# A change to a kernel

A Trainium2 kernel in raw Bass. Each change is traced through the code before it is run; then its result is given, and at the end why.

## The inputs

From the reference program:

~~~python
D_MODEL = 1024
BATCH = 1
SEQ = 512
DEPTH = 1
MIX_WIDTH = D_MODEL
DA_HEADS = 4
DA_QK_DIM = 64
DA_V_DIM = 2 * DA_QK_DIM
DA_WIDTH = DA_HEADS * DA_V_DIM
RET_HEADS = 4
RET_QK_DIM = 64
RET_V_DIM = 2 * RET_QK_DIM
RET_WIDTH = RET_HEADS * RET_V_DIM
Q_BLOCK = 128
RET_CHUNK = 128
EPS = 1e-6
DA_Q_COLS = DA_HEADS * 2 * DA_QK_DIM
DA_K_COLS = DA_HEADS * 2 * DA_QK_DIM
DA_V_COLS = DA_WIDTH
DA_G_COLS = DA_WIDTH
RET_Q_COLS = RET_HEADS * RET_QK_DIM
RET_K_COLS = RET_HEADS * RET_QK_DIM
RET_V_COLS = RET_WIDTH
RET_G_COLS = RET_WIDTH
IN_WIDTH = DA_Q_COLS + DA_K_COLS + DA_V_COLS + DA_G_COLS + RET_Q_COLS + RET_K_COLS + RET_V_COLS + RET_G_COLS
CONV_WIDTH = D_MODEL
CONV_K = 3
N_Q_HEADS = 16
N_KV_HEADS = 4
HEAD_DIM = 64
ATTN_WIDTH = N_Q_HEADS * HEAD_DIM
KV_WIDTH = N_KV_HEADS * HEAD_DIM
WINDOW = 128
BLOCK = 128
N_BRANCHES = 2
NEG_INF = -1e30
IN_COLS = sum(IN_SIZES)
SPLIT_POINTS = tuple(int(c) for c in np.cumsum(IN_SIZES)[:-1])
_drawn_inputs = setup_inputs
def setup_inputs(seed=0):
    out = dict(first_inputs(seed))
    for name, value in second_inputs(seed + 1).items():
        if name != "x":
            out[name + "_2"] = value
    return out
def setup_inputs(seed=0):
    import zlib
    import numpy as np
    out = dict(_drawn_inputs(seed))
    spreads = {}
    factors = {'norm_w': 3.102,
     'q_norm_w': 8.0,
     'k_norm_w': 8.0,
     'lambda_q1': 64.0,
     'lambda_q2': 3.71,
     'lambda_k2': 5.695,
     'subln_w': 8.0,
     'q_norm_g_2': 39.417,
     'k_norm_g_2': 33.595,
     'sinks_2': 64.0,
     'gate_b_2': 64.0,
     'norm_g_2': 3.589}
    for name, (base, spread) in spreads.items():
        noise = np.random.default_rng([zlib.crc32(name.encode()), seed]).standard_normal(out[name].shape)
        drawn = base * np.exp(spread * noise) if base else spread * noise
        out[name] = __import__('jax').numpy.asarray(drawn.astype(out[name].dtype))
    for name, factor in factors.items():
        out[name] = (out[name] * factor).astype(out[name].dtype)
    return out
~~~

## The kernel

This version passes the check below. Parts that the changes do not touch are left out, as marked.

~~~python
from contextlib import ExitStack
import concourse.bass as bass
from concourse import mybir
F32 = mybir.dt.float32
F32R = mybir.dt.float32r
I32 = mybir.dt.int32
ALU = mybir.AluOpType
ACT = mybir.ActivationFunctionType
AXX = mybir.AxisListType.X
P = 128
S = 512
ST = S // P
D = 1024
KC = D // P
EPS = 1e-6
LAMBDA_INIT = 0.8 - 0.6
HD = 64
QK_SCALE = HD ** -0.5
DA_HEADS = 4
RET_HEADS = 4
KV_HEADS = 4
GROUP = 4
TAB = (2 * ST - 1) * P
CENTRE = (ST - 1) * P
BIG = 1e30
R_GATE = 3 * KC
R_KW = R_GATE + 2 * KC
ROWS = R_KW + 5
SLOTS = 4
SPLIT_AHEAD = 2
RSQRT_SEED = 0x5F3759DF
NAT, TRA = "natural", "transposed"
(U_K, U_Q, U_V, U_RQK, U_RV, U_GA, U_GR, U_O0, U_O1, U_KV, U_Q20, U_Q21, U_Z0, U_Z1) = range(14)
U_CONV = 14
U_GATE_A = U_CONV + KC
U_GATE_B = U_GATE_A + KC // 2
U_OUT = U_GATE_B + KC // 2
UNITS = U_OUT + 2
PIECES = 4 * UNITS
# ... lines 40 to 58 left out
UNIT = [unit_columns(u) for u in range(UNITS)]
NATURAL_BEFORE = [sum(UNIT[v][0] == NAT for v in range(u)) for u in range(UNITS)]
DA_STEPS = DA_HEADS * ST
WIN_STEPS = ST * KV_HEADS
DA_FIRST = 4 * U_RQK
RET_FIRST = DA_STEPS + 6
WIN_FIRST = 4 * U_Z0 + 5
XS_HOOKS = (9, 10, 11, 12, 13, 14, 20, 21)
TURNS = [("KT", U_Q, 0), ("QT", U_V, 0), ("KT2", U_Q20, 0), ("QT2", U_Q21, 0), ("QT2", U_Z0, 4)]
def steps_after(n, half):
    out = []
    i = 2 * n + half
    if 0 <= i < 4:
        out.append(("XT", 4 + i))
    i = 2 * (n - 4 * U_O1 - 1) + half
    if 0 <= i < 4:
        out.append(("XT", KC + i))
    i = 2 * (n - 4 * U_KV) + half - 1
    if 0 <= i < 4:
        out.append(("XT", KC + 4 + i))
    for b, unit in enumerate((U_K, U_KV)):
        i = 2 * (n - 4 * unit) + half
        if i == 4:
            out.append(("RS_X", b))
        if i == 6:
            out.append(("RS_ROW", b))
    if (n, half) == (2, 1):
        out.append(("ROWS", 0))
    i = 2 * (n - 4 * U_GA) + half
    if 2 <= i < 2 + 2 * KC and i % 2 == 0:
        out.append(("GATE", i // 2 - 1))
    for kind, unit, first in TURNS:
        j = 2 * (n - 4 * unit) + half - (4 if kind == "QT" else 3)
        if 0 <= j < 4:
            out.append((kind, first + j))
    i = 2 * (n - 4 * U_KV) + half
    if i in XS_HOOKS:
        out.append(("XS", XS_HOOKS.index(i)))
    if (n, half) == (3, 0):
        out.append(("DECAYS", 0))
    g = 2 * (n - DA_FIRST) + half
    if 3 <= g < DA_STEPS + 3:
        out.append(("AV", g - 3))
    if 2 <= g < DA_STEPS + 2:
        out.append(("TW", g - 2))
    if 0 <= g < DA_STEPS:
        out.append(("S", g))
# ... lines 106 to 117 left out
    h, odd = divmod(g - RET_FIRST, 2)
    if not odd:
        if 0 <= h < RET_HEADS:
            out += [("KV", h), ("RS", h)]
        if 1 <= h < RET_HEADS + 1:
            out.append(("RA", h - 1))
    finals = {20: 0, 21: 1, 23: 2, 25: 3, 27: 4, 29: 5, 31: 6, 34: 7}
    if g in finals:
        out.append(("F", finals[g]))
    if odd and 1 <= h < RET_HEADS + 1:
        out.append(("RB", h - 1))
    k, phase = divmod(2 * (n - WIN_FIRST) + half, 3)
    if phase == 0:
# ... lines 131 to 145 left out
def tiles_wait(n, half):
    k, phase = divmod(2 * (n - WIN_FIRST) + half, 3)
    return half == 1 and 0 <= k < WIN_STEPS + 2 and phase in (0, 1)
STEPS = {(n, half): steps_after(n, half) for n in range(PIECES) for half in range(2)}
BANK_T_USERS = ("KT", "QT", "TW", "F", "KT2", "QT2", "TP")
T_USE = {}
# ... lines 152 to 156 left out
def tiles_done(n, half):
    u, q = divmod(n, 4)
    if UNIT[u][0] == TRA:
        return [(u, q)] if half == 1 else []
    return [(u, 2 * half), (u, 2 * half + 1)] if q == 3 else []
def build(nc, a):
    with ExitStack() as ctx:
        def sb(name, shape, dt=F32, stack=ctx):
            return stack.enter_context(nc.sbuf_tensor(name, shape, dt))
        def sem(name):
            return ctx.enter_context(nc.semaphore(name))
# ... lines 168 to 174 left out
        ident = sb("ident", [P, P])
        mask = sb("mask", [P, 2 * P])
        own = sb("own", [P, P])
        cols = sb("cols", [P, ROWS])
        norm_cols = sb("norm_cols", [P, 2 * KC])
        qws = sb("qws", [P, 1]); q2ws = sb("q2ws", [P, 1]); sub_s = sb("sub_s", [P, 1])
        lam_s = sb("lam_s", [P, 2]); lam_e = sb("lam_e", [P, 2]); neg_lam = sb("neg_lam", [P, 1])
        lam_j = sb("lam_j", [P, HD])
        dec = sb("dec", [P, 8]); dec_a = sb("dec_a", [P, 8]); dec_e = sb("dec_e", [P, 8])
# ... lines 184 to 198 left out
        kw, qw, k2w, q2w, sub_w = (cols[:, r:r + 1] for r in range(R_KW, ROWS))
        start = ExitStack()
        x_in = sb("x_in", [P, ST, D], stack=start)
        sq_x = sb("sq_x", [P, ST, D], stack=start)
        norm_rows = sb("norm_rows", [2 * KC, P], stack=start)
        rows = sb("rows", [ROWS, P], stack=start); lam_v = sb("lam_v", [P, 4, HD], stack=start)
# ... lines 205 to 216 left out
        prob = sb("prob", [P, 2, 2, S], stack=one)
# ... lines 218 to 221 left out
        sq = sb("sq", [P, S], stack=one)
# ... lines 223 to 236 left out
        stage = prob[:].rearrange("p a b s -> p (a b) s")
# ... lines 238 to 270 left out
        def q2(h):
            if h < 8:
                return q2_stack[:, h, :].rearrange("p (s q) -> p s q", s=ST)
            return (yc_hi if h < 12 else yc_lo)[:, 2:2 + ST, (h % 4) * P:(h % 4 + 1) * P]
        def halves(c):
            return (slice(0, HD), slice(HD, P))[::1 - 2 * c]
        stage2 = prob2[:].rearrange("p a b s -> p (a b s)").rearrange("p (t s) -> p t s", t=4)
        proj = ctx.enter_context(nc.psum_tensor("proj", [P, SLOTS, S], F32))
        score = ctx.enter_context(nc.psum_tensor("score", [P, 2, S], F32))
        bank_t = ctx.enter_context(nc.psum_tensor("bank_t", [P, S], F32))
        bank_o = ctx.enter_context(nc.psum_tensor("bank_o", [P, S], F32))
        def o2_heads(rows_, odd):
            return bank_o[rows_, :].rearrange("p (c odd q) -> p c odd q", c=2, odd=2)[:, :, odd, :]
        x_landed = [sem(f"x_landed{s}") for s in range(ST)]
# ... lines 285 to 287 left out
        rows_turned = sem("rows_turned")
        raw_landed = [sem(f"raw_landed{i}") for i in range(SLOTS)]
        hi_done = sem("hi_done")
        w_split = sem("w_split")
        piece_done = sem("piece_done")
        natural_done = sem("natural_done")
        evacuated = [sem(f"evacuated{b}") for b in range(SLOTS)]
        xt_done = sem("xt_done")
        xt_hi_done = sem("xt_hi_done")
        xt_split = sem("xt_split")
# ... lines 298 to 300 left out
        rs_done = sem("rs_done")
        diag_done = sem("diag_done"); rs_turned = sem("rs_turned"); rs_row_done = sem("rs_row_done")
        xt_scaled = sem("xt_scaled")
        dec_abs = sem("dec_abs"); dec_exp = sem("dec_exp")
        lam_sum = sem("lam_sum"); lam_exp = sem("lam_exp")
        weights_ready = sem("weights_ready")
# ... lines 307 to 333 left out
        def wait_tile(eng, u, j):
            if UNIT[u][0] == NAT and j < 3:
                eng.wait_ge(natural_done, 3 * NATURAL_BEFORE[u] + j + 1)
            else:
                eng.wait_ge(piece_done, 4 * u + j + 1)
        def wait_evacuated(eng, u, j):
            eng.wait_ge(evacuated[j], u + 1)
        def bank(u, j):
            return proj[:, j, :]
        turn_banks = [bank_t, bank_o]
        xt_banks = [score[:, 0, :], score[:, 1, :], bank_o[:], bank_t[:]]
        N_PARAMS = 18
        block = ctx.enter_context(nc.Block())
        @block.sync
        def _(sp):
            def load_piece(n):
                u, q = divmod(n, 4)
                kind, cols = UNIT[u]
                if kind == NAT:
                    w, c = cols[0]
                    src = a[w][0, 256 * q:256 * q + 256, c:c + 512].rearrange("(k p) c -> p k c", p=P)
                    dst = w_raw[:, n % SLOTS, :].rearrange("p (k c) -> p k c", k=2)
                else:
                    w, c = cols[q]
                    src = a[w][0, :, c:c + P].rearrange("(k p) c -> p k c", p=P)
                    dst = w_raw[:, n % SLOTS, :].rearrange("p (k c) -> p k c", k=KC)
                sp.dma_start(dst, src).then_inc(raw_landed[n % SLOTS], 16)
            for s in range(ST):
                sp.dma_start(x_in[:, s, :], a["x"][0, s * P:(s + 1) * P, :]).then_inc(x_landed[s], 16)
                if s == 1:
                    load_piece(0)
            def load_parameters():
                sp.dma_start(rows[0:R_GATE, :], a["conv_w_2"][0].rearrange("k (t p) -> (k t) p", p=P)).then_inc(params, 16)
                sp.dma_start(rows[R_GATE:R_KW, :], a["gate_b_2"].rearrange("o (t p) -> (o t) p", p=P)).then_inc(params, 16)
                for i, w in enumerate(("k_norm_w", "q_norm_w", "k_norm_g_2", "q_norm_g_2")):
                    for h in range(2):
                        sp.dma_start(rows[R_KW + i:R_KW + i + 1, h * HD:(h + 1) * HD], a[w]).then_inc(params, 16)
                sp.dma_start(rows[ROWS - 1:ROWS, :], a["subln_w"]).then_inc(params, 16)
                for i, w in enumerate(("lambda_q1", "lambda_q2", "lambda_k1", "lambda_k2")):
                    sp.dma_start(lam_v[:, i, :], a[w][0, :].partition_broadcast(P)).then_inc(params, 16)
                for i, w in enumerate(("ret_decay_fwd", "ret_decay_bwd")):
                    sp.dma_start(dec[:, 4 * i:4 * i + 4], a[w][0, :].partition_broadcast(P)).then_inc(params, 16)
                sp.dma_start(sink[:], a["sinks_2"][0, :].partition_broadcast(P)).then_inc(params, 16)
            for n in range(1, PIECES):
                if n == SLOTS:
                    load_parameters()
                if n >= SLOTS:
                    sp.wait_ge(piece_done, n - SLOTS + 1)
                load_piece(n)
            for h in range(2):
                for s in range(ST):
                    wait_evacuated(sp, U_OUT + h, s)
                    sp.dma_start(a["out"][0, s * P:(s + 1) * P, h * 512:(h + 1) * 512],
                                 x1[:, s, h * 512:(h + 1) * 512]).then_inc(out_written, 16)
            sp.wait_ge(out_written, 16 * 2 * ST)
        @block.gpsimd
        def _(pool):
            pool.memset(ident[:], 0.0).then_inc(pool_chain, 1)
            pool.wait_ge(pool_chain, 1)
            pool.affine_select(out=ident[:], in_=ident[:], compare_op=ALU.not_equal, fill=1.0, base=0,
                               pattern=[[-1, P]], channel_multiplier=1).then_inc(setup, 1)
            pool.iota(table[:, 0, :].bitcast(I32), pattern=[[1, TAB]], base=-CENTRE, channel_multiplier=-1).then_inc(setup, 1)
            pool.memset(mask[:], 0.0).then_inc(pool_chain, 1)
            pool.wait_ge(pool_chain, 2)
            pool.affine_select(out=mask[:], in_=mask[:], compare_op=ALU.is_ge, fill=BIG, base=P,
                               pattern=[[-1, 2 * P]], channel_multiplier=1).then_inc(pool_chain, 1)
            pool.wait_ge(pool_chain, 3)
            pool.affine_select(out=mask[:], in_=mask[:], compare_op=ALU.is_ge, fill=BIG, base=-1,
                               pattern=[[1, 2 * P]], channel_multiplier=-1).then_inc(pool_chain, 1)
            pool.memset(own[:], 1.0).then_inc(pool_chain, 1)
            pool.wait_ge(pool_chain, 5)
            pool.affine_select(out=own[:], in_=own[:], compare_op=ALU.is_ge, fill=0.0, base=0,
                               pattern=[[1, P]], channel_multiplier=-1).then_inc(setup_mask, 1)
            for n in range(PIECES):
                slot = n % SLOTS
                pool.wait_ge(raw_landed[slot], 16 * (n // SLOTS) + 16)
                if n >= SLOTS:
                    pool.wait_ge(piece_done, n - SLOTS + 1)
                pool.tensor_scalar(w_hi[:, slot, :], w_raw[:, slot, :], 1.0, 1.0, ALU.mult, ALU.mult).then_inc(hi_done, 1)
        @block.scalar
        def _(act):
# ... lines 415 to 417 left out
            def done(ins):
                chain[0] += 1
                ins.then_inc(act_chain, 1)
                act.wait_ge(act_chain, chain[0])
            def take_xt(m):
                b, c = divmod(m, KC)
                act.wait_ge(xt_done, m + 1)
                if m == KC + 4:
                    act.wait_ge(ssq_done, 3 * ST)
                act.activation(x_raw[b][0][:, c, :], xt_banks[c % 4], ACT.Copy, scale=norm_cols[:, m:m + 1]).then_inc(xt_hi_done, 1)
            def row_squares(s):
                act.wait_ge(x_landed[s], 16)
                act.activation(sq_x[:, s, :], x_in[:, s, :], ACT.Square, accum_out=ssq[:, s:s + 1]).then_inc(ssq_done, 1)
            row_squares(0)
            row_squares(1)
            act.wait_ge(norms_ready, 1)
            for c in range(4):
                take_xt(c)
            row_squares(2)
            row_squares(3)
            squares = [0]
            def square(dst, src):
                if squares[0]:
                    act.wait_ge(sq_used, squares[0])
                act.activation(dst, src, ACT.Square).then_inc(sq_done, 1)
                squares[0] += 1
            def distance_table(h):
                act.activation(table[:, h % 2, :], diff[:], ACT.Abs, scale=2.0 ** (-8.0 * (h + 1) / DA_HEADS)).then_inc(distance_done, 1)
            last_tanh = ()
            def take_low(m):
                act.wait_ge(av2_done, m + 1)
                if m:
                    act.wait_ge(o2_gated, m)
                for odd in range(2):
                    act.activation(o2_sum[odd * HD:(odd + 1) * HD, :, :], o2_heads(slice(HD, P), odd), ACT.Copy).then_inc(o2_low, 1)
            def take_retention(m):
                act.wait_ge(rt_done, m + 1)
                if m == 6:
                    act.wait_ge(av_done, DA_STEPS)
                dst = rkT[:, m, :] if m < 2 else q_decT[:, m - 2, :] if m < 6 else rqT[:, m - 6, :]
                act.activation(dst, score[:, m % 2, :], ACT.Copy).then_inc(rt_free, 1)
            for n in range(PIECES):
                for half in range(2):
# ... lines 461 to 463 left out
                    for u, j in tiles_done(n, half):
# ... lines 465 to 468 left out
                        wait_tile(act, u, j)
                        b = bank(u, j)
                        if u in (U_K, U_Q):
                            if u == U_Q:
                                act.wait_ge(heads_done, ST)
                            act.wait_ge(rs_done, 1)
                            act.activation(stage[:, j, :], b, ACT.Copy, scale=rs_x[:, 0, j:j + 1]).then_inc(evacuated[j], 1)
                            if u == U_K:
                                wait_evacuated(act, u, j)
                                square(sq[:], stage[:, j, :])
                        elif u == U_V:
                            act.wait_ge(t_done, T_USE[("KT", 3)] + 1)
                            act.activation(va[:, j, :], b, ACT.Copy, scale=rs_x[:, 0, j:j + 1]).then_inc(evacuated[j], 1)
                        elif u == U_RQK:
                            act.wait_ge(t_done, T_USE[("KT", 3)] + 1)
                            act.activation(rqk[:, j, 0:256], b[:, 0:256], ACT.Copy, scale=rs_x[:, 0, j:j + 1])
# ... lines 485 to 524 left out
                            last_tanh = (u, j)
                            if u < U_GATE_A:
                                act.activation(th2[:], b, ACT.Tanh, scale=0.5).then_inc(th_done, 1)
                            else:
                                t = 2 * ((u - U_GATE_A) % (KC // 2)) + j // 2 + (KC if u >= U_GATE_B else 0)
                                act.activation(th2[:], b, ACT.Tanh, bias=half_b[:, t:t + 1], scale=0.5).then_inc(evacuated[j], 1)
                    if (n, half) == (4 * U_Q + 3, 1):
                        for j in range(ST):
                            wait_evacuated(act, U_Q, j)
                            square(sq[:], stage[:, j, :])
                    for kind, m in STEPS[(n, half)]:
                        if kind == "XT":
                            take_xt(m)
                        elif kind == "RS_ROW":
                            act.wait_ge(rs_turned, m + 1)
                            act.activation(rs_row[m], bank_o[:], ACT.Copy).then_inc(rs_row_done, 1)
                        elif kind == "ROWS":
                            act.wait_ge(dec_abs, 1)
                            act.activation(dec_e[:], dec_a[:], ACT.Exp, scale=-1.0).then_inc(dec_exp, 1)
                            act.wait_ge(lam_sum, 1)
                            act.activation(lam_e[:], lam_s[:], ACT.Exp).then_inc(lam_exp, 1)
                        elif kind == "KT":
                            if m == 0:
                                act.wait_ge(weights_ready, 1)
                            act.wait_ge(t_done, T_USE[(kind, m)] + 1)
                            for mp in range(2):
# ... lines 551 to 554 left out
                        elif kind == "QT":
                            act.wait_ge(t_done, T_USE[(kind, m)] + 1)
                            for mp in range(2):
                                here, _ = halves(mp)
                                act.activation(q_stack[here, 2 * m + mp, :], bank_t[here, :], ACT.Copy, scale=qws[here, :]).then_inc(qk_hi_done, 1)
                        elif kind == "TW":
                            act.wait_ge(t_done, T_USE[(kind, m)] + 1)
                            if m >= 2:
                                act.wait_ge(av_done, m - 1)
                            act.activation(wT[:, m % 2, :], bank_t[:], ACT.Copy).then_inc(t_free, 1)
                        elif kind == "S":
                            act.wait_ge(neg_max, m + 1)
# ... lines 567 to 587 left out
                        elif kind == "KT2":
                            act.wait_ge(t_done, T_USE[(kind, m)] + 1)
                            act.activation(k2_hi[:, m, :], bank_t[:], ACT.Copy, scale=k2w).then_inc(qk2_hi_done, 1)
                        elif kind == "QT2":
                            act.wait_ge(t_done, T_USE[(kind, m)] + 1)
# ... lines 593 to 611 left out
                        elif kind == "TP":
                            tiles = 1 if m < KV_HEADS else 2
                            act.wait_ge(pT_done, m + 1)
                            if m:
                                act.wait_ge(av2_done, m)
                            act.activation(pT_hi[:, 0:tiles, :, :], pT[:, 0:tiles, :, :], ACT.Copy).then_inc(pT_hi_done, 1)
                    if (n, half) == (4 * U_V, 0):
                        act.wait_ge(diff_done, 1)
                        act.wait_ge(rs_turned, 1)
                        distance_table(0)
                        distance_table(1)
                    if (n, half) == (4 * U_RQK, 0):
                        act.wait_ge(decay_arg, 1)
# ... lines 625 to 630 left out
        def _(dve):
            chain = [0]
            def done(ins):
                chain[0] += 1
                ins.then_inc(dve_chain, 1)
                dve.wait_ge(dve_chain, chain[0])
            def rsqrt(n, width):
                v, y, t = rs_v[:, 0:n], rs_y[:, 0:n], rs_t[:, 0:n]
                done(dve.tensor_scalar(v, v, 1.0 / width, EPS, ALU.mult, ALU.add))
                done(dve.tensor_scalar(t.bitcast(I32), v.bitcast(I32), 1, None, ALU.logical_shift_right))
                done(dve.tensor_scalar(y.bitcast(I32), t.bitcast(I32), -1.0, float(RSQRT_SEED), ALU.mult, ALU.add))
                for _ in range(3):
                    done(dve.scalar_tensor_tensor(out=t, in0=y, scalar=-0.5, in1=y, op0=ALU.mult, op1=ALU.mult))
                    done(dve.tensor_tensor(t, t, v, ALU.mult))
                    done(dve.scalar_tensor_tensor(out=y, in0=t, scalar=1.5, in1=y, op0=ALU.add, op1=ALU.mult))
            def take_xt_low(m):
                b, c = divmod(m, KC)
                dve.wait_ge(xt_hi_done, m + 1)
                dve.scalar_tensor_tensor(out=x_raw[b][1][:, c, :], in0=xt_banks[c % 4], scalar=norm_cols[:, m:m + 1],
                                         in1=x_raw[b][0][:, c, :].bitcast(F32), op0=ALU.mult, op1=ALU.subtract).then_inc(xt_split, 1)
            def split_piece(n):
                slot = n % SLOTS
                dve.wait_ge(hi_done, n + 1)
                dve.tensor_tensor(w_lo[:, slot, :], w_raw[:, slot, :], w_hi[:, slot, :].bitcast(F32),
                                  ALU.subtract).then_inc(w_split, 1)
            dve.wait_ge(norms_turned, 1)
            dve.tensor_copy(norm_cols[:], bank_t[:, 0:2 * KC]).then_inc(norms_ready, 1)
            dve.wait_ge(norms_ready, 1)
            split_piece(0)
            for c in range(4):
                take_xt_low(c)
            split_piece(1)
            def prepare_parameters():
                dve.wait_ge(params, 16 * N_PARAMS)
                done(dve.tensor_scalar(dec_a[:], dec[:], -1.0, None, ALU.mult))
                dve.tensor_tensor(dec_a[:], dec_a[:], dec[:], ALU.max).then_inc(dec_abs, 1)
                dve.wait_ge(rows_turned, 1)
                done(dve.tensor_copy(cols[:], bank_t[:, 0:ROWS]))
                done(dve.tensor_tensor_reduce(lam_j[:], lam_v[:, 0, :], lam_v[:, 2, :], 1.0, 0.0, ALU.mult, ALU.add, lam_s[:, 0:1]))
                dve.tensor_tensor_reduce(lam_j[:], lam_v[:, 1, :], lam_v[:, 3, :], 1.0, 0.0, ALU.mult, ALU.add,
                                         lam_s[:, 1:2]).then_inc(lam_sum, 1)
                dve.tensor_scalar(q2ws[:], q2w, QK_SCALE, None, ALU.mult)
                dve.tensor_scalar(sub_s[:], sub_w, 1.0 - LAMBDA_INIT, 0.5, ALU.mult, ALU.mult)
                dve.tensor_scalar(neg_sink[:], sink[:], -1.0, None, ALU.mult)
                dve.tensor_scalar(half_b[:], gate_b, 0.5, None, ALU.mult)
                dve.tensor_scalar(qws[:], qw, QK_SCALE, None, ALU.mult).then_inc(weights_ready, 1)
                dve.wait_ge(dec_exp, 1)
                done(dve.tensor_scalar(dec_z[:], dec_e[:], 2.0, None, ALU.add))
                done(dve.reciprocal(dec_z[:], dec_z[:]))
                done(dve.tensor_tensor(dec_z[:], dec_z[:], dec_e[:], ALU.mult))
                done(dve.tensor_tensor(dec_q[:], dec_z[:], dec_z[:], ALU.mult))
                done(dve.tensor_scalar(dec_p[:], dec_q[:], 1.0 / 17, None, ALU.mult))
                for k in range(15, 2, -2):
                    done(dve.scalar_tensor_tensor(out=dec_p[:], in0=dec_p[:], scalar=1.0 / k, in1=dec_q[:], op0=ALU.add, op1=ALU.mult))
                done(dve.scalar_tensor_tensor(out=dec_p[:], in0=dec_p[:], scalar=1.0, in1=dec_z[:], op0=ALU.add, op1=ALU.mult))
                done(dve.tensor_scalar(dec_p[:], dec_p[:], 2.0, None, ALU.mult))
                done(dve.scalar_tensor_tensor(out=log_g[:], in0=dec[:], scalar=0.0, in1=dec_p[:], op0=ALU.min, op1=ALU.subtract))
                done(dve.tensor_scalar(neg_log_b[:], log_g[:, 4:8], -1.0, None, ALU.mult))
                dve.wait_ge(lam_exp, 1)
                done(dve.scalar_tensor_tensor(out=neg_lam[:], in0=lam_e[:, 1:2], scalar=LAMBDA_INIT, in1=lam_e[:, 0:1],
                                              op0=ALU.subtract, op1=ALU.subtract))
                dve.wait_ge(setup, 2)
                dve.tensor_copy(diff[:], table[:, 0, :].bitcast(I32)).then_inc(diff_done, 1)
            def prepare_decays():
                dve.wait_ge(diff_done, 1)
                minus_p = diff[:, CENTRE:CENTRE + 1]
                for k, (sign, steps) in enumerate(((-1.0, 1.0), (1.0, P), (1.0, P - 1.0), (-1.0, 0.0))):
                    dve.tensor_scalar(steps_to[:, k:k + 1], minus_p, sign, float(steps), ALU.mult, ALU.add).then_inc(dve_chain, 1)
                    chain[0] += 1
                dve.wait_ge(dve_chain, chain[0])
                for k in range(4):
                    dve.tensor_scalar(ret_c[:, k, :], log_g[:, 4 * (k % 2):4 * (k % 2) + 4], steps_to[:, k:k + 1], None, ALU.mult)
                dve.tensor_scalar(ret_c[:, 4:6, :], log_g[:].rearrange("p (c h) -> p c h", c=2), float(P), None, ALU.mult)
                near = diff[:, CENTRE:CENTRE + P]
                for h in range(RET_HEADS):
                    done(dve.tensor_scalar(dmat[:, h, :], near, neg_log_b[:, h:h + 1], None, ALU.mult))
                    last = dve.scalar_tensor_tensor(out=dmat[:, h, :], in0=near, scalar=log_g[:, h:h + 1], in1=dmat[:, h, :],
                                                    op0=ALU.mult, op1=ALU.min)
                last.then_inc(decay_arg, 1)
            sums = [0]
            def head_sums(dst, buf, heads):
                sums[0] += 1
                dve.wait_ge(sq_done, sums[0])
                dve.tensor_reduce(dst, buf.rearrange("p (h d) -> p h d", h=heads), AXX, ALU.add).then_inc(sq_used, 1)
# ... lines 715 to 803 left out
            def take_steps(n, half):
                for kind, m in STEPS[(n, half)]:
                    if kind == "XT":
                        take_xt_low(m)
                    elif kind == "RS_X":
# ... lines 809 to 814 left out
                        if m == 0:
                            dve.tensor_scalar(rs_k[:], rs_y[:, 0:ST], QK_SCALE, None, ALU.mult)
                        dve.tensor_copy(rs_x[:, m, :], rs_y[:, 0:ST]).then_inc(rs_done, 1)
                        dve.memset(ones[m], 1.0)
                        dve.tensor_tensor(diag[m].rearrange("p (s r) -> p s r", s=ST), ident[:].unsqueeze(1).broadcast_to([P, ST, P]),
                                          rs_y[:, 0:ST].unsqueeze(2).broadcast_to([P, ST, P]), ALU.mult).then_inc(diag_done, 1)
                        dve.wait_ge(diag_done, m + 1)
                    elif kind == "ROWS":
                        prepare_parameters()
                    elif kind == "DECAYS":
                        prepare_decays()
                    elif kind in ("KT", "QT"):
                        for mp in range(2):
                            here, there = halves(mp)
                            dve.wait_ge(qk_hi_done, 2 * T_USE[(kind, m)] + mp + 1)
                            dst, high, scale = (k_lo2, k_hi2, kw) if kind == "KT" else (q_stack, q_stack, qws)
                            b = turn_banks[m % 2 if kind == "KT" else 0]
                            for r in ((here, there) if kind == "KT" else (there,)):
# ... lines 833 to 859 left out
                    elif kind == "S":
# ... lines 861 to 867 left out
                        for mp in range(2):
                            dve.tensor_tensor_reduce(prob[:, sl, mp, :], score[:, mp, :], table[:, h % 2, CENTRE - i * P:CENTRE - i * P + S],
                                                     1.0, -3e38, ALU.subtract, ALU.max, mx[:, sl, mp:mp + 1]).then_inc(score_read, 1)
                        dve.wait_ge(score_read, 2 * m + 2)
                        dve.tensor_scalar(neg_mx[:, sl, :], mx[:, sl, :], -1.0, None, ALU.mult).then_inc(neg_max, 1)
                    elif kind == "W":
                        sl = m % 2
# ... lines 875 to 981 left out
                    elif kind == "AG":
# ... lines 983 to 985 left out
                        for odd in range(2):
                            r = slice(odd * HD, (odd + 1) * HD)
                            dve.wait_ge(o2_low, 2 * m + odd + 1)
                            dve.tensor_tensor(o2_sum[r, :, :], o2_heads(slice(0, HD), odd), o2_sum[r, :, :], ALU.add).then_inc(o2_summed, 1)
                        dve.wait_ge(o2_summed, 2 * m + 2)
                        g2 = gT2[:, 2 * j:2 * j + 2, i * P:(i + 1) * P]
                        dve.scalar_tensor_tensor(out=g2, in0=o2_sum[:], scalar=0.5, in1=g2, op0=ALU.mult, op1=ALU.mult).then_inc(o2_gated, 1)
                    elif kind == "OS":
                        dve.wait_ge(o2_gated, WIN_STEPS)
                        done(dve.tensor_copy(o2_hi[:, m, :], gT2[:, m, :]))
                        dve.tensor_tensor(o2_lo[:, m, :], gT2[:, m, :], o2_hi[:, m, :].bitcast(F32), ALU.subtract).then_inc(o2_split, 1)
            for n in range(PIECES):
                if n + SPLIT_AHEAD < PIECES:
                    split_piece(n + SPLIT_AHEAD)
                for half in range(2):
                    if n < WIN_FIRST:
                        take_tiles(n, half)
                    take_steps(n, half)
                    if half == 0 and tiles_wait(n - 1, 1):
                        take_tiles(n - 1, 1)
                    if n >= WIN_FIRST and not tiles_wait(n, half):
                        take_tiles(n, half)
        @block.tensor
        def _(pe):
            def products(out, left, right, first, last):
                pe.matmul(out, left[0], right[0], start=first, stop=False)
                pe.matmul(out, left[0], right[1], start=False, stop=False)
                return pe.matmul(out, left[1], right[0], start=False, stop=last)
            def transposes(step, sources, outs):
                if step[0] == "TP" and step[1]:
                    pe.wait_ge(pT_done, step[1])
                elif step[0] == "KT":
                    if step[1] >= 2:
                        pe.wait_ge(t_free, T_USE[step] - 1)
                elif T_USE[step]:
                    pe.wait_ge(t_free, T_USE[step])
                for src, dst in zip(sources, outs):
                    last = pe.transpose(dst, src, ident[:])
                last.then_inc(t_done, 1)
            def quarters(t):
                return [t[:, c * P:(c + 1) * P] for c in range(4)]
            def step(kind, m):
                if kind == "XT":
                    b, c = divmod(m, KC)
                    if b:
                        for s in range(ST):
                            wait_evacuated(pe, U_O0 + c // 4, s)
                    if c >= 4:
                        pe.wait_ge(xt_split, m - 3)
                    for src, dst in zip([x_rows[b][:, s, c * P:(c + 1) * P] for s in range(ST)], quarters(xt_banks[c % 4])):
                        last = pe.transpose(dst, src, ident[:])
                    last.then_inc(xt_done, 1)
                elif kind == "RS_ROW":
                    pe.wait_ge(diag_done, m + 1)
                    pe.wait_ge(xt_split, KC * m + KC - 1)
                    pe.matmul(bank_o[:], ones[m], diag[m], start=True, stop=True).then_inc(rs_turned, 1)
                elif kind == "ROWS":
                    pe.wait_ge(params, 16 * N_PARAMS)
                    pe.wait_ge(xt_split, KC)
                    pe.transpose(bank_t[:, 0:ROWS], rows[:], ident[0:ROWS, 0:ROWS]).then_inc(rows_turned, 1)
                elif kind in ("KT", "QT"):
                    pe.wait_ge(heads_done, ST if kind == "KT" else 2 * ST)
                    src = k_heads if kind == "KT" else stage
                    transposes((kind, m), [src[:, s, m * P:(m + 1) * P] for s in range(ST)], quarters(turn_banks[m % 2 if kind == "KT" else 0]))
                elif kind == "S":
                    h, i = divmod(m, ST)
# ... lines 1052 to 1063 left out
                elif kind == "AV":
                    h, i = divmod(m, ST)
                    pe.wait_ge(t_free, T_USE[("TW", m)] + 1)
                    if m == 0:
                        for j in range(ST):
                            wait_evacuated(pe, U_V, j)
                    if i == 0 and h:
                        pe.wait_ge(o_free, h)
# ... lines 1072 to 1146 left out
                elif kind == "AV2":
# ... lines 1148 to 1156 left out
                    for c in range(tiles):
                        v_parts = v2[:, i - c, j, :, :].rearrange("p c d -> p (c d)")
                        pe.matmul(bank_o[:], v_parts, pT_hi[:, c, :, :].rearrange("p r q -> p (r q)"), start=c == 0, stop=False)
                        last = pe.matmul(bank_o[:], v_parts, pT_lo[:, c, :, :].rearrange("p r q -> p (r q)"), start=False, stop=c == tiles - 1)
                    last.then_inc(av2_done, 1)
            pe.wait_ge(setup, 1)
            pe.wait_ge(norms_landed, 32)
            pe.transpose(bank_t[:, 0:2 * KC], norm_rows[:], ident[0:2 * KC, 0:2 * KC]).then_inc(norms_turned, 1)
            pe.wait_ge(norms_ready, 1)
            for s in range(ST):
                pe.wait_ge(x_landed[s], 16)
                for c in range(4):
                    last = pe.transpose(xt_banks[c][:, s * P:(s + 1) * P], x_in[:, s, c * P:(c + 1) * P], ident[:])
                    if s == ST - 1:
                        last.then_inc(xt_done, 1)
            for n in range(PIECES):
                u, q = divmod(n, 4)
                slot = n % SLOTS
                if u in (U_KV, U_Q20, U_Q21):
                    left = x_raw[1]
                elif u in (U_O0, U_O1):
                    left = (mix_hi, mix_lo)
                elif u >= U_OUT:
                    left = (yc_hi, yc_lo)
                else:
                    left = (xt_hi, xt_lo)
                if UNIT[u][0] == NAT:
                    w = [t[:, slot, :].rearrange("p (k c) -> p k c", k=2) for t in (w_hi, w_lo)]
                    order = [(kk, s) for kk in range(2) for s in range(ST)] if q < 3 else [(kk, s) for s in range(ST) for kk in range(2)]
                    for e, (kk, s) in enumerate(order):
                        if q == 0 and kk == 0 and u:
                            pe.wait_ge(evacuated[s], u)
                        if u in (U_K, U_KV) and (s == 0 or q == 3):
                            pe.wait_ge(xt_split, (KC if u == U_KV else 0) + 2 * q + kk + 1)
                        if u == U_O0 and (s == 0 or q == 3):
                            pe.wait_ge(mixed, 2 * q + kk + 1)
                        if u == U_OUT and (s == 0 or q == 3):
                            pe.wait_ge(merged, 2 * q + kk + 1)
                        if e == 0:
                            pe.wait_ge(w_split, n + 1)
                        k = 2 * q + kk
                        last = products(bank(u, s), [t[:, k, s * P:(s + 1) * P] for t in left], [t[:, kk, :] for t in w],
                                        k == 0, k == KC - 1)
                        if e == 7:
                            last.then_inc(piece_done, 1)
                        elif q == 3 and kk == 1:
                            last.then_inc(natural_done, 1)
# ... lines 1204 to 1206 left out
                else:
# ... lines 1208 to 1217 left out
                    pe.wait_ge(evacuated[q], u)
                    pe.wait_ge(w_split, n + 1)
                    for k in range(KC):
                        last = products(bank(u, q), [t[:, k, :] for t in w], [t[:, k, :] for t in right], k == 0, k == KC - 1)
                        if k == KC - 1:
                            last.then_inc(piece_done, 1)
                        if k % 4 == 3:
                            for kind, m in STEPS[(n, k // 4)]:
                                step(kind, m)
_INS = ["x", "norm_w", "w_in", "q_norm_w", "k_norm_w", "lambda_q1", "lambda_k1", "lambda_q2", "lambda_k2", "subln_w",
        "ret_decay_fwd", "ret_decay_bwd", "w_out", "norm_g_2", "w_in_2", "conv_w_2", "q_norm_g_2", "k_norm_g_2",
        "sinks_2", "w_conv_out_2", "w_attn_out_2", "gate_b_2", "w_out_2"]
def kernel(**inputs):
# ... lines 1231 to 1236 left out
    for name in _INS:
        v = _np.ascontiguousarray(inputs[name])
        arrays[f"in_{name}_dram"] = v
        args[name] = nc.dram_tensor(f"in_{name}_dram", v.shape, _mybir.dt.from_np(v.dtype), kind="ExternalInput").ap()
    args["out"] = nc.dram_tensor("out_0_dram", (1, S, D), _mybir.dt.float32, kind="ExternalOutput").ap()
# ... lines 1242 to 1245 left out
~~~

## The check

Each version is built for the chip and then run in the instruction-level simulator with its race detector on. The run must end, and the outputs must be finite and agree with the reference within bounds. A version can fail by a data race, a semaphore race, a deadlock, NaN or inf, wrong values, a read of memory that it has not written, or a refusal by the build. The simulator fills memory that was never written with NaN and refuses most reads of bytes that still belong to an earlier tile.

## Change 1, to the kernel above

~~~diff
--- before.py
+++ after.py
@@ -27,7 +27,7 @@
 R_KW = R_GATE + 2 * KC
 ROWS = R_KW + 5
 SLOTS = 4
-SPLIT_AHEAD = 2
+SPLIT_AHEAD = 3
 RSQRT_SEED = 0x5F3759DF
 NAT, TRA = "natural", "transposed"
 (U_K, U_Q, U_V, U_RQK, U_RV, U_GA, U_GR, U_O0, U_O1, U_KV, U_Q20, U_Q21, U_Z0, U_Z1) = range(14)
@@ -68,8 +68,8 @@
 def steps_after(n, half):
     out = []
     i = 2 * n + half
-    if 0 <= i < 4:
-        out.append(("XT", 4 + i))
+    if 0 <= i < 6:
+        out.append(("XT", 2 + i))
     i = 2 * (n - 4 * U_O1 - 1) + half
     if 0 <= i < 4:
         out.append(("XT", KC + i))
@@ -84,6 +84,8 @@
             out.append(("RS_ROW", b))
     if (n, half) == (2, 1):
         out.append(("ROWS", 0))
+    if (n, half) == (4 * U_V, 1):
+        out.append(("PARAMS", 0))
     i = 2 * (n - 4 * U_GA) + half
     if 2 <= i < 2 + 2 * KC and i % 2 == 0:
         out.append(("GATE", i // 2 - 1))
@@ -94,7 +96,7 @@
     i = 2 * (n - 4 * U_KV) + half
     if i in XS_HOOKS:
         out.append(("XS", XS_HOOKS.index(i)))
-    if (n, half) == (3, 0):
+    if (n, half) == (4 * U_V + 2, 1):
         out.append(("DECAYS", 0))
     g = 2 * (n - DA_FIRST) + half
     if 3 <= g < DA_STEPS + 3:
@@ -121,7 +123,7 @@
             out += [("KV", h), ("RS", h)]
         if 1 <= h < RET_HEADS + 1:
             out.append(("RA", h - 1))
-    finals = {20: 0, 21: 1, 23: 2, 25: 3, 27: 4, 29: 5, 31: 6, 34: 7}
+    finals = {21: 0, 22: 1, 23: 2, 25: 3, 27: 4, 29: 5, 33: 6, 35: 7}
     if g in finals:
         out.append(("F", finals[g]))
     if odd and 1 <= h < RET_HEADS + 1:
@@ -358,10 +360,10 @@
                     src = a[w][0, :, c:c + P].rearrange("(k p) c -> p k c", p=P)
                     dst = w_raw[:, n % SLOTS, :].rearrange("p (k c) -> p k c", k=KC)
                 sp.dma_start(dst, src).then_inc(raw_landed[n % SLOTS], 16)
-            for s in range(ST):
-                sp.dma_start(x_in[:, s, :], a["x"][0, s * P:(s + 1) * P, :]).then_inc(x_landed[s], 16)
-                if s == 1:
-                    load_piece(0)
+            for i in range(4):
+                cols_i = slice(256 * i, 256 * i + 256)
+                sp.dma_start(x_in[:, :, cols_i], a["x"][0, :, cols_i].rearrange("(s p) c -> p s c", p=P)).then_inc(x_landed[i], 16)
+                load_piece(i)
             def load_parameters():
                 sp.dma_start(rows[0:R_GATE, :], a["conv_w_2"][0].rearrange("k (t p) -> (k t) p", p=P)).then_inc(params, 16)
                 sp.dma_start(rows[R_GATE:R_KW, :], a["gate_b_2"].rearrange("o (t p) -> (o t) p", p=P)).then_inc(params, 16)
@@ -374,11 +376,9 @@
                 for i, w in enumerate(("ret_decay_fwd", "ret_decay_bwd")):
                     sp.dma_start(dec[:, 4 * i:4 * i + 4], a[w][0, :].partition_broadcast(P)).then_inc(params, 16)
                 sp.dma_start(sink[:], a["sinks_2"][0, :].partition_broadcast(P)).then_inc(params, 16)
-            for n in range(1, PIECES):
-                if n == SLOTS:
-                    load_parameters()
-                if n >= SLOTS:
-                    sp.wait_ge(piece_done, n - SLOTS + 1)
+            load_parameters()
+            for n in range(SLOTS, PIECES):
+                sp.wait_ge(piece_done, n - SLOTS + 1)
                 load_piece(n)
             for h in range(2):
                 for s in range(ST):
@@ -426,15 +426,12 @@
                     act.wait_ge(ssq_done, 3 * ST)
                 act.activation(x_raw[b][0][:, c, :], xt_banks[c % 4], ACT.Copy, scale=norm_cols[:, m:m + 1]).then_inc(xt_hi_done, 1)
             def row_squares(s):
-                act.wait_ge(x_landed[s], 16)
+                for i in range(4):
+                    act.wait_ge(x_landed[i], 16)
                 act.activation(sq_x[:, s, :], x_in[:, s, :], ACT.Square, accum_out=ssq[:, s:s + 1]).then_inc(ssq_done, 1)
-            row_squares(0)
-            row_squares(1)
             act.wait_ge(norms_ready, 1)
-            for c in range(4):
-                take_xt(c)
-            row_squares(2)
-            row_squares(3)
+            take_xt(0)
+            take_xt(1)
             squares = [0]
             def square(dst, src):
                 if squares[0]:
@@ -472,10 +469,9 @@
                             if u == U_Q:
                                 act.wait_ge(heads_done, ST)
                             act.wait_ge(rs_done, 1)
+                            if (u, j) == (U_K, 0):
+                                act.wait_ge(lam_sum, 1)
                             act.activation(stage[:, j, :], b, ACT.Copy, scale=rs_x[:, 0, j:j + 1]).then_inc(evacuated[j], 1)
-                            if u == U_K:
-                                wait_evacuated(act, u, j)
-                                square(sq[:], stage[:, j, :])
                         elif u == U_V:
                             act.wait_ge(t_done, T_USE[("KT", 3)] + 1)
                             act.activation(va[:, j, :], b, ACT.Copy, scale=rs_x[:, 0, j:j + 1]).then_inc(evacuated[j], 1)
@@ -528,6 +524,10 @@
                             else:
                                 t = 2 * ((u - U_GATE_A) % (KC // 2)) + j // 2 + (KC if u >= U_GATE_B else 0)
                                 act.activation(th2[:], b, ACT.Tanh, bias=half_b[:, t:t + 1], scale=0.5).then_inc(evacuated[j], 1)
+                    if n == 4 * U_K + 3:
+                        for j in (2 * half, 2 * half + 1):
+                            wait_evacuated(act, U_K, j)
+                            square(sq[:], stage[:, j, :])
                     if (n, half) == (4 * U_Q + 3, 1):
                         for j in range(ST):
                             wait_evacuated(act, U_Q, j)
@@ -535,10 +535,13 @@
                     for kind, m in STEPS[(n, half)]:
                         if kind == "XT":
                             take_xt(m)
+                            if m in (4, 5):
+                                row_squares(2 * m - 8)
+                                row_squares(2 * m - 7)
                         elif kind == "RS_ROW":
                             act.wait_ge(rs_turned, m + 1)
                             act.activation(rs_row[m], bank_o[:], ACT.Copy).then_inc(rs_row_done, 1)
-                        elif kind == "ROWS":
+                        elif kind == "PARAMS":
                             act.wait_ge(dec_abs, 1)
                             act.activation(dec_e[:], dec_a[:], ACT.Exp, scale=-1.0).then_inc(dec_exp, 1)
                             act.wait_ge(lam_sum, 1)
@@ -615,7 +618,7 @@
                             if m:
                                 act.wait_ge(av2_done, m)
                             act.activation(pT_hi[:, 0:tiles, :, :], pT[:, 0:tiles, :, :], ACT.Copy).then_inc(pT_hi_done, 1)
-                    if (n, half) == (4 * U_V, 0):
+                    if (n, half) == (4 * U_V + 3, 0):
                         act.wait_ge(diff_done, 1)
                         act.wait_ge(rs_turned, 1)
                         distance_table(0)
@@ -657,23 +660,24 @@
             dve.tensor_copy(norm_cols[:], bank_t[:, 0:2 * KC]).then_inc(norms_ready, 1)
             dve.wait_ge(norms_ready, 1)
             split_piece(0)
-            for c in range(4):
-                take_xt_low(c)
+            take_xt_low(0)
+            take_xt_low(1)
             split_piece(1)
-            def prepare_parameters():
+            def prepare_columns():
                 dve.wait_ge(params, 16 * N_PARAMS)
-                done(dve.tensor_scalar(dec_a[:], dec[:], -1.0, None, ALU.mult))
-                dve.tensor_tensor(dec_a[:], dec_a[:], dec[:], ALU.max).then_inc(dec_abs, 1)
                 dve.wait_ge(rows_turned, 1)
-                done(dve.tensor_copy(cols[:], bank_t[:, 0:ROWS]))
+                done(dve.tensor_copy(cols[:], score[:, 0, 0:ROWS]))
                 done(dve.tensor_tensor_reduce(lam_j[:], lam_v[:, 0, :], lam_v[:, 2, :], 1.0, 0.0, ALU.mult, ALU.add, lam_s[:, 0:1]))
                 dve.tensor_tensor_reduce(lam_j[:], lam_v[:, 1, :], lam_v[:, 3, :], 1.0, 0.0, ALU.mult, ALU.add,
                                          lam_s[:, 1:2]).then_inc(lam_sum, 1)
+                dve.tensor_scalar(qws[:], qw, QK_SCALE, None, ALU.mult).then_inc(weights_ready, 1)
+            def prepare_parameters():
+                done(dve.tensor_scalar(dec_a[:], dec[:], -1.0, None, ALU.mult))
+                dve.tensor_tensor(dec_a[:], dec_a[:], dec[:], ALU.max).then_inc(dec_abs, 1)
                 dve.tensor_scalar(q2ws[:], q2w, QK_SCALE, None, ALU.mult)
                 dve.tensor_scalar(sub_s[:], sub_w, 1.0 - LAMBDA_INIT, 0.5, ALU.mult, ALU.mult)
                 dve.tensor_scalar(neg_sink[:], sink[:], -1.0, None, ALU.mult)
                 dve.tensor_scalar(half_b[:], gate_b, 0.5, None, ALU.mult)
-                dve.tensor_scalar(qws[:], qw, QK_SCALE, None, ALU.mult).then_inc(weights_ready, 1)
                 dve.wait_ge(dec_exp, 1)
                 done(dve.tensor_scalar(dec_z[:], dec_e[:], 2.0, None, ALU.add))
                 done(dve.reciprocal(dec_z[:], dec_z[:]))
@@ -820,6 +824,8 @@
                                           rs_y[:, 0:ST].unsqueeze(2).broadcast_to([P, ST, P]), ALU.mult).then_inc(diag_done, 1)
                         dve.wait_ge(diag_done, m + 1)
                     elif kind == "ROWS":
+                        prepare_columns()
+                    elif kind == "PARAMS":
                         prepare_parameters()
                     elif kind == "DECAYS":
                         prepare_decays()
@@ -995,9 +1001,9 @@
                         done(dve.tensor_copy(o2_hi[:, m, :], gT2[:, m, :]))
                         dve.tensor_tensor(o2_lo[:, m, :], gT2[:, m, :], o2_hi[:, m, :].bitcast(F32), ALU.subtract).then_inc(o2_split, 1)
             for n in range(PIECES):
-                if n + SPLIT_AHEAD < PIECES:
-                    split_piece(n + SPLIT_AHEAD)
                 for half in range(2):
+                    if half == 1 and n + SPLIT_AHEAD < PIECES:
+                        split_piece(n + SPLIT_AHEAD)
                     if n < WIN_FIRST:
                         take_tiles(n, half)
                     take_steps(n, half)
@@ -1005,6 +1011,8 @@
                         take_tiles(n - 1, 1)
                     if n >= WIN_FIRST and not tiles_wait(n, half):
                         take_tiles(n, half)
+                    if (n, half) == (0, 0):
+                        split_piece(2)
         @block.tensor
         def _(pe):
             def products(out, left, right, first, last):
@@ -1030,6 +1038,10 @@
                     if b:
                         for s in range(ST):
                             wait_evacuated(pe, U_O0 + c // 4, s)
+                    if b == 0 and c % 2 == 0:
+                        pe.wait_ge(x_landed[c // 2], 16)
+                    if m == 3:
+                        pe.wait_ge(norms_ready, 1)
                     if c >= 4:
                         pe.wait_ge(xt_split, m - 3)
                     for src, dst in zip([x_rows[b][:, s, c * P:(c + 1) * P] for s in range(ST)], quarters(xt_banks[c % 4])):
@@ -1041,8 +1053,8 @@
                     pe.matmul(bank_o[:], ones[m], diag[m], start=True, stop=True).then_inc(rs_turned, 1)
                 elif kind == "ROWS":
                     pe.wait_ge(params, 16 * N_PARAMS)
-                    pe.wait_ge(xt_split, KC)
-                    pe.transpose(bank_t[:, 0:ROWS], rows[:], ident[0:ROWS, 0:ROWS]).then_inc(rows_turned, 1)
+                    pe.wait_ge(xt_split, 5)
+                    pe.transpose(score[:, 0, 0:ROWS], rows[:], ident[0:ROWS, 0:ROWS]).then_inc(rows_turned, 1)
                 elif kind in ("KT", "QT"):
                     pe.wait_ge(heads_done, ST if kind == "KT" else 2 * ST)
                     src = k_heads if kind == "KT" else stage
@@ -1160,15 +1172,10 @@
                         last = pe.matmul(bank_o[:], v_parts, pT_lo[:, c, :, :].rearrange("p r q -> p (r q)"), start=False, stop=c == tiles - 1)
                     last.then_inc(av2_done, 1)
             pe.wait_ge(setup, 1)
+            step("XT", 0)
             pe.wait_ge(norms_landed, 32)
             pe.transpose(bank_t[:, 0:2 * KC], norm_rows[:], ident[0:2 * KC, 0:2 * KC]).then_inc(norms_turned, 1)
-            pe.wait_ge(norms_ready, 1)
-            for s in range(ST):
-                pe.wait_ge(x_landed[s], 16)
-                for c in range(4):
-                    last = pe.transpose(xt_banks[c][:, s * P:(s + 1) * P], x_in[:, s, c * P:(c + 1) * P], ident[:])
-                    if s == ST - 1:
-                        last.then_inc(xt_done, 1)
+            step("XT", 1)
             for n in range(PIECES):
                 u, q = divmod(n, 4)
                 slot = n % SLOTS
@@ -1183,6 +1190,24 @@
                 if UNIT[u][0] == NAT:
                     w = [t[:, slot, :].rearrange("p (k c) -> p k c", k=2) for t in (w_hi, w_lo)]
                     order = [(kk, s) for kk in range(2) for s in range(ST)] if q < 3 else [(kk, s) for s in range(ST) for kk in range(2)]
+                    if n == 0:
+                        order = []
+                        for kk in range(2):
+                            for l, r in ((0, 0), (1, 0), (0, 1)):
+                                if l == r:
+                                    pe.wait_ge(hi_done, 1)
+                                    pe.wait_ge(xt_hi_done, kk + 1)
+                                elif l:
+                                    pe.wait_ge(xt_split, kk + 1)
+                                else:
+                                    pe.wait_ge(w_split, 1)
+                                for s in range(ST):
+                                    last = pe.matmul(bank(u, s), left[l][:, kk, s * P:(s + 1) * P], w[r][:, kk, :],
+                                                     start=kk + l + r == 0, stop=False)
+                            if kk:
+                                last.then_inc(piece_done, 1)
+                            for kind, m in STEPS[(0, kk)]:
+                                step(kind, m)
                     for e, (kk, s) in enumerate(order):
                         if q == 0 and kk == 0 and u:
                             pe.wait_ge(evacuated[s], u)
~~~

### Trace

1. The diff, hunk by hunk.
 - SPLIT_AHEAD goes from 2 to 3. XT hooks now cover m=2..7 at (0,0)..(2,1).
 - PARAMS is new at (8,1). DECAYS moves from (3,0) to (10,1). F moves to g=21,22,23,25,27,29,33,35.
 - SP: `x` loads by 256-column block, pieces 0..3 between the blocks, then the parameters, then pieces 4 up.
 - ACT: two early `take_xt`; squares of x after XT 4 and 5; a `lam_sum` wait before the first `stage` write; U_K squares after the tile loop; exponentials under PARAMS; distance tables at (11,0).
 - DVE: `prepare_parameters` is cut in two; `cols` comes from `score[:, 0]`; splits sit at half 1, and piece 2 after (0,0).
 - PE: XT waits on `x_landed`; ROWS goes to `score[:, 0]`; the prelude is shorter; piece 0 has its own matmul order.

2. Loads. Block i holds columns 256i..256i+255, which are chunks 2i and 2i+1. PE runs `pe.wait_ge(x_landed[c // 2], 16)` for even c, and odd c follows on the same queue, so XT 2 waits on block 1 and XT 6 on block 3. `row_squares` waits for all four. The destination keeps partitions in dim 0. Pieces 0..3 fill slots 0..3; piece 4 waits `piece_done` 1 and takes `raw_landed[0]` from 16 to 32. Parameter DMAs number 1+1+8+1+4+2+1 = 18, matching `N_PARAMS`.

3. PSUM banks at the start. XT 0 and 1 use the two score banks, XT 2 `bank_o`, XT 3 `bank_t`. The norms transpose also lands in `bank_t`. Can XT 3 overwrite it early? `if m == 3: pe.wait_ge(norms_ready, 1)` stands behind the DVE copy. XT 4 waits `xt_split` 1, XT 7 waits 4: each is the split of the bank's former chunk, and that split waited for ACT's read through `xt_hi_done`. Closed.

4. ROWS in `score[:, 0]`. The last chunk there is 4, and its split is the fifth: `pe.wait_ge(xt_split, 5)`. DVE waits `rows_turned`, then copies 45 columns. The next printed user of the score banks is S at n=12, which needs keys and queries that DVE and ACT make after this copy; its own waits are partly left out. KT 0 takes `bank_t` after `heads_done`, which follows the DVE read of chunk 7.

5. Piece 0. For kk=0 the order is hi·hi, lo·hi, hi·lo over four proj banks. `start=kk + l + r == 0` is true once per bank, so the Trainium skill's rule that the first matmul of a group clears its bank's bits is kept, and each group has its own bank. The waits are `hi_done` 1, `xt_hi_done` kk+1, `xt_split` kk+1 and `w_split` 1. `piece_done` rises once, at the last matmul of kk=1. `order = []` empties the old loop, so steps run once if the left-out hook lines sit inside that loop; they are not printed.

6. Does the start deadlock? PE issues XT 0, norms, XT 1. DVE copies the norms, splits piece 0, takes chunks 0 and 1, splits piece 1. ACT takes chunks 0 and 1 after `norms_ready`. PE piece 0 then has everything. XT 2 feeds DVE at (0,0), then piece 2 is split; at (0,1) piece 3 is split and chunk 3 taken. Piece 1 needs `xt_split` 3 and 4, both available without piece 1. At (1,1) DVE splits piece 4, which needs piece 0 done. Closed.

7. Further splits. At (n,1) `split_piece(n+3)` needs `hi_done` n+4, so Pool needs piece n-1 done. A middle trip, n=13: piece 12 waits tiles of unit 2, taken at (11,1) at the latest. In the window part, deferred tiles of n-1 are taken at the end of (n,0), before the split at (n,1). The last trip is n=PIECES-4. `w_lo` slot reuse is ordered by the same Pool wait on `piece_done`.

8. Start buffers under `stage`. ACT formerly waited `lam_sum` at (2,1). That wait moves to PARAMS, but `if (u, j) == (U_K, 0): act.wait_ge(lam_sum, 1)` precedes the first `stage` write. `lam_sum` follows `rows_turned` and the first reduction's `done`. x_in reads by PE precede chunk 7, which ACT took; x squares precede `rs_done`, subject to the left-out head of RS_X.

9. RS_X at (2,0) writes `ones[0]` and `diag[0]`. Chunk 7 is now transposed from x_in at (2,1), later than that. Do these buffers share bytes with x_in? Their definitions are left out, so the question stays open and carries no finding.

10. Squares. ACT evacuates tiles 0,1 at (3,0), then squares 0, waits `sq_used` 1, squares 1. `wait_evacuated` orders each read of `stage`. DVE consumes in the same order, with counts unchanged. x squares at (1,0) and (1,1) all precede RS_X at (2,0) on ACT's side.

11. The cut parameters. `weights_ready` now covers `cols` and `qws`. KT 0 at (5,1) needs `kw`; QT at (10,0) needs `qws`: both covered. `half_b`, `q2ws`, `sub_s` and `neg_sink` are made at (8,1). Does ACT read `half_b` unordered? ACT waits `diff_done` at (11,0), and `diff_done` comes from a later DVE instruction after many completion waits; the gate units come far later. DVE waits `dec_exp` and `lam_exp`, which ACT gives in its own PARAMS step at the same hook. ACT's old `diff_done` wait at (8,0) would have blocked that, but it moved to (11,0).

12. Tables and decays. `distance_table` at (11,0) precedes S at (12,0), and its write follows the DVE read of the iota. DECAYS at (10,1) has `diff` and `log_g`; ACT waits `decay_arg` at (12,0). PE has no printed branch for PARAMS and falls through, as for DECAYS.

13. F. U_O0 starts at n=28, g=32. Pieces 28 and 29 need `mixed` 1..4; piece 30 needs 5 and 6, with F 5 at g=29; piece 31 needs 7 and 8, with F 6 at (28,1) and F 7 at (29,1). No wait precedes its producer. F 6 now follows RB 3 at g=31, where it used to precede it; the buffers of RB are left out, so this is a second open place.

14. Weighing. No printed line yields a fault. The riskiest new access is the `stage` write over the old parameter buffers, closed by `act.wait_ge(lam_sum, 1)`. Residual risk is a data race at `diag[0]` or in the moved F. The forecast is a pass.

Verdict before the run: it passes the check (chance of passing: 71 in 100).

### Result

The version passed the check.

## Why change 1 passed

A near version failed with a data race:

~~~text
RaceCondition: Single-core race (core 0)
WRITE(prob) without proper synchronization with prior op READ(lam_v) which is DVE instruction #34, but this WRITE is only synchronized with DVE instructions through #32.
Prior Instruction I-1759 : DVE TENSOR_TENSOR_REDUCE wait:S[dve_chain]>=14 out=[dt.float32@lam_j_set:[[64, 128], [1, 64]], dt.float32@lam_s_set:[[2, 128], [1, 1]]] in=[dt.float32@lam_v_set:[[256, 128], [1, 64]], dt.float32@lam_v_set+128:[[256, 128], [1, 64]], 0, 1] isa_opcode=174 verify=True op_name=TENSOR_TENSOR_REDUCE rd1_en=True subdim=0 shape=CustomDveShape.TTSS imm2=0.0 row=1 perf_max=0 stateful=False 
[cut]
~~~

From that version to this one:

~~~diff
--- before.py
+++ after.py
@@ -470,4 +470,6 @@
                                 act.wait_ge(heads_done, ST)
                             act.wait_ge(rs_done, 1)
+                            if (u, j) == (U_K, 0):
+                                act.wait_ge(lam_sum, 1)
                             act.activation(stage[:, j, :], b, ACT.Copy, scale=rs_x[:, 0, j:j + 1]).then_inc(evacuated[j], 1)
                         elif u == U_V:
~~~

The place most easily broken is ACT's first write of `stage`, a view of `prob`. The near version's message shows that a write of `prob` and a read of `lam_v` touch the same bytes.

In the passing kernel before the change, ACT's ROWS step at (2,1) ran `act.wait_ge(lam_sum, 1)`, ahead of the U_K tiles at (3,0). The change moves that step to PARAMS at (8,1). On DVE the two reductions over `lam_v` stay at (2,1), in `prepare_columns`, one hook after RS_X gives `rs_done` at (2,0). The older `act.wait_ge(rs_done, 1)` therefore does not cover them.

The line that keeps it right is the added `if (u, j) == (U_K, 0): act.wait_ge(lam_sum, 1)`. `lam_sum` is raised by the second reduction, and the first was awaited through `done` before that.

The near version differs only by lacking these two lines. Its message names a write of `prob` against DVE #34, ordered only through #32. The printed operands, `lam_v_set` and `lam_v_set+128`, are `lam_v[:, 0, :]` and `lam_v[:, 2, :]`: the first reduction.

The deciding rule, that a write must be ordered after an earlier read of the same bytes, comes from the message.

The trace in hindsight. The forecast was right. Step 8 decided it: it saw the `lam_sum` wait leave (2,1) and named the line before the first `stage` write that replaces it. Step 14 called that the riskiest new access, which the near version's run confirms.



Two doubts were left open on left-out lines: step 9 (`ones[0]` and `diag[0]` against `x_in`, while chunk 7 is transposed at (2,1)) and step 13 (F 6 now behind RB 3). The pass shows that the race detector found no fault in either in this run; it settles nothing about a chip. Step 13 did not mention F 1, which moves from g=21 to g=22 and so behind KV 0 and RS 0; the pass covers that as well. Steps 4, 5 and 8 also leaned partly on left-out lines.

To carry over. When a change moves a step to a later hook, list the waits that went with it and check that each early write into memory shared with another buffer still has a wait covering that buffer's last read.
